# A change to a kernel

A Trainium2 kernel in raw Bass. Each change is traced through the code before it is run; then its result is given, and at the end why.

## The inputs

From the reference program:

~~~python
D_MODEL = 1024
BATCH = 1
SEQ = 256
DEPTH = 2
GRID_W = 64
CTX_LEN = 256
N_MIXERS = 3
NORM_EPS = 1e-6
CHUNK = 64
GLA_HEADS = 4
GLA_KEY = D_MODEL // 2
GLA_VAL = D_MODEL
GLA_DK = GLA_KEY // GLA_HEADS
GLA_DV = GLA_VAL // GLA_HEADS
GLA_RANK = 16
GLA_GATE_NORM = 16.0
GLA_IN = 2 * GLA_KEY + 2 * GLA_VAL + 2 * GLA_RANK
RW_HEAD = 64
RW_HEADS = D_MODEL // RW_HEAD
RW_DECAY_LORA = 64
RW_A_LORA = 64
RW_G_LORA = 160
RW_GN_EPS = 64e-5
MB_INNER = 2 * D_MODEL
MB_HEADDIM = 64
MB_HEADS = MB_INNER // MB_HEADDIM
MB_GROUPS = 4
MB_HPG = MB_HEADS // MB_GROUPS
MB_STATE = 128
MB_BC = MB_GROUPS * MB_STATE
MB_CONV_W = 5
MB_CONV_CH = MB_INNER + 2 * MB_BC
MB_IN = 2 * MB_INNER + 2 * MB_BC + 2 * MB_HEADS
D_FF = 2816
N_EXPERTS = 8
TOP_K = 2
D_FF_EXPERT = 3584
N_GLA = len(range(0, DEPTH, N_MIXERS))
N_RWKV = len(range(1, DEPTH, N_MIXERS))
N_MAMBA = len(range(2, DEPTH, N_MIXERS))
N_DENSE = len(range(0, DEPTH, 2))
N_MOE = len(range(1, DEPTH, 2))
~~~

The reference program's inputs, by name, type and shape:

~~~text
x: float32 [1, 256, 1024]
c: float32 [1, 1024]
ctx: float32 [1, 256, 1024]
c_ctx: float32 [1024]
mod_w: float32 [2, 1024, 6144]
mod_b: float32 [2, 6144]
norm_g: float32 [2, 4, 1024]
gla_w_in: float32 [1, 1024, 3104]
gla_w_g2: float32 [1, 2, 16, 512]
gla_b_g: float32 [1, 2, 512]
gla_norm_g: float32 [1, 256]
gla_w_out: float32 [1, 1024, 1024]
rw_mu: float32 [1, 6, 1024]
rw_w_rkv: float32 [1, 3, 1024, 1024]
rw_w_o: float32 [1, 1024, 1024]
rw_w0: float32 [1, 2, 1024]
rw_w1: float32 [1, 2, 1024, 64]
rw_w2: float32 [1, 2, 64, 1024]
rw_a0: float32 [1, 2, 1024]
rw_a1: float32 [1, 2, 1024, 64]
rw_a2: float32 [1, 2, 64, 1024]
rw_g1: float32 [1, 1024, 160]
rw_g2: float32 [1, 160, 1024]
rw_k_k: float32 [1, 1024]
rw_k_a: float32 [1, 1024]
rw_r_k: float32 [1, 16, 64]
rw_ln_g: float32 [1, 1024]
rw_ln_b: float32 [1, 1024]
mb_w_in: float32 [0, 1024, 5184]
mb_conv_w: float32 [0, 5, 3072]
mb_conv_b: float32 [0, 3072]
mb_dt_bias: float32 [0, 2, 32]
mb_a_log: float32 [0, 2, 32]
mb_d: float32 [0, 32]
mb_norm_g: float32 [0, 2048]
mb_w_out: float32 [0, 2048, 1024]
ff_w_gu: float32 [1, 1024, 5632]
ff_w_d: float32 [1, 2816, 1024]
moe_router: float32 [1, 1024, 8]
moe_w_gu: float32 [1, 8, 1024, 7168]
moe_w_d: float32 [1, 8, 3584, 1024]
~~~

## The kernel

This version passes the check below. Parts that the changes do not touch are left out, as marked.

~~~python
import concourse.bass as bass
from concourse import mybir
from contextlib import ExitStack
import itertools
import numpy as np
F32 = mybir.dt.float32
ALU = mybir.AluOpType
ACT = mybir.ActivationFunctionType
AX = mybir.AxisListType
P = 128
D = 1024
KT = D // P
SEG = 256
TOK = 2 * SEG
CH = 64
NCH = TOK // CH
EPS = 1e-6
GH, GDK, GDV, GRANK = 4, 128, 256, 16
# ... lines 19 to 56 left out
VEC = {}
# ... lines 58 to 60 left out
        VEC[_name] = _n * P + _row
        _row += _rows
HP = D // P
SC = SEG // CH
GW = 64
# ... lines 66 to 68 left out
NE, FE = 8, 3584
# ... lines 70 to 89 left out
GCOLS = 896
GT_N = GCOLS // P
GROUPS = FE // GCOLS
BLOCK = GCOLS // 2
# ... lines 94 to 100 left out
def hybrid_backbone(nc, A, out):
    ctx = ExitStack()
    with ctx:
# ... lines 104 to 109 left out
        ring_arena = sb("ring_arena", RING * SLOT + ARENA)
        ring, arena = ring_arena[:, 0:RING * SLOT], ring_arena[:, RING * SLOT:]
        vecs = sb("vecs", 3 * P)
# ... lines 113 to 126 left out
        def at(off, *dims):
            n = 1
            for d in dims:
                n *= d
            assert off + n <= ARENA, (off, n)
            v = arena[:, off:off + n]
            if len(dims) == 2:
                return v.rearrange("p (a b) -> p a b", a=dims[0])
            if len(dims) == 3:
                return v.rearrange("p (a b c) -> p a b c", a=dims[0], b=dims[1])
            return v
# ... lines 138 to 173 left out
        RR = at(14336, SC, HP, CH)
        YY = at(22528, SC, HP, CH)
        XX = at(16384, KT, SEG)
        KD = [at(16384, SC, HP, CH), KEY]
# ... lines 178 to 184 stand in the diff
        G1 = at(30464, SEG)
        G2 = masks2[0:GRK - P, 0:SEG]
        LW1_LAT, LA1_LAT = (v.rearrange("p (k n) -> p k n", k=KT) for v in (sq, ntmp))
        LW2_LAT, LA2_LAT = at(22528, D), at(23552, D)
# ... lines 189 to 192 left out
        EYES = EYE2.unsqueeze(1).to_broadcast([P, HP, CH])
# ... lines 194 to 201 left out
        WORK = []
# ... lines 203 to 205 left out
        for d in range(2):
            WORK.append({name: double(8 * d + 2 * n) for n, name in enumerate(("AI0", "AI1", "Z0", "ZT"))})
            WORK[d].update(zip(RING_NAMES, ring_tiles[16 + d::2]))
            WORK[d].update(zip(ARENA_NAMES, arena_tiles[d::2]))
            WORK[d]["ST"] = X[:, :, CH * d:CH * d + CH]
        V_TOK = [by_pair(std[:, :]), by_pair(rstd[:, :])] + [X[:, :, CH * (2 + n):CH * (2 + n) + CH] for n in range(2)]
        U1 = sqn[:, :].rearrange("p (c a b) -> p c a b", c=SC, a=HP)
# ... lines 213 to 264 left out
        S = {n: sem(n) for n in (
            "x_in vec_in small_in consts zeroed "
            "ff_mm x_t x_t_out vec_t vec_out csil csil_zero mod_mm mod_copy mod_sel mod_add mod_out "
            "sq_ready sq_used std_ready nt_ready h_ready post_done "
            "pj pj_out gla_prep_v gla_prep_s kd_t kd_t_out "
            "att att_out att_m sup snew sinter y_out fn_sq fn_ss fn_std fn_done "
# ... lines 271 to 286 left out
        def turned_tiles():
            for c in range(GT_N):
                lo = c * P
                while lo < c * P + P:
                    hi = min(c * P + P, lo - lo % BLOCK + BLOCK)
                    yield c, lo // BLOCK, lo % BLOCK, slice(lo - c * P, hi - c * P)
                    lo = hi
# ... lines 294 to 343 left out
        dv_s = [sem(f"scan_dve{d}") for d in range(2)]
# ... lines 345 to 355 left out
        def cols256(w, n, width=256):
# ... lines 357 to 372 left out
        for name, col, r, at_pj, tiles in (("gla_v", 1024, 1, 13, 4), ("gla_r", 2048, 2, 33, 2)):
            for i, v in enumerate(cols256(w_in_gla[:, col:col + 1024], 4)):
                stream(f"{name}{i}", [v], "pj", at_pj + tiles * i, tiles)
# ... lines 376 to 391 left out
        PROJ_END = [49 + 50, 49 + 50 + 60]
        KEY_PJ = [p + 34 for p in PJ1]
        MIX_DONE = [PJ1[sg] + n for sg, ns in enumerate(((1, 18, 42, 50), (1, 18, 42, 50, 58, 60))) for n in ns]
        for sg in range(2):
# ... lines 396 to 401 left out
        PE_STEPS, DV_STEPS, AC_STEPS, FR_STEPS = [], [], [], []
        for lat in range(2):
# ... lines 404 to 410 left out
        class Steps:
            def __init__(self, steps, sems):
                self.steps, self.sems = steps, sems
            def value(self, lat, i, name):
                n = len(self.steps[lat])
                return SC * len(self.steps[0]) * lat + i * n + self.steps[lat].index(name) + 1
            def before(self, lat, i):
                return SC * len(self.steps[0]) * lat + i * len(self.steps[lat])
        PES, DVS, ACS, FRS = Steps(PE_STEPS, pe_s), Steps(DV_STEPS, dv_s), Steps(AC_STEPS, ac_s), Steps(FR_STEPS, fr_s)
# ... lines 420 to 428 left out
        def _(sp):
# ... lines 430 to 459 left out
            def gate_up(e, n, units, first=True):
                for u in units:
                    g, half, kp = u // 8, u // 4 % 2, u % 4
                    col = half * FE + GCOLS * g
                    src = gu[e, 256 * kp:256 * kp + 256, col:col + GCOLS].rearrange("(k p) n -> p k n", p=P)
                    sp.wait_ge(S["gu_used"], GU_UNITS * n + u + 1)
                    sp.dma_start(gu_slots[u % GU_RING].rearrange("p (k n) -> p k n", k=2), src).then_inc(gu_in[u % GU_RING], 16)
            def down(e, n, units, first=True):
                for u in units:
                    src = wd[e, SEG * u:SEG * u + SEG, :].rearrange("(k p) n -> p k n", p=P)
# ... lines 470 to 506 left out
        def _(pool):
# ... lines 508 to 535 left out
            for q in range(2):
# ... lines 537 to 556 left out
                for m in range(6):
                    h, b, nb = 2 ** m, 2 ** (m + 1), CH // 2 ** (m + 1)
                    for w in range(2):
                        cols = LM[m][w].rearrange("p (n z) -> p n z", z=b)
                        link(g.memset(cols[rows, :, (0 if w == 0 else h):(h if w == 0 else b)], 0.0))
                        lo = h if w == 1 else 0
# ... lines 563 to 565 left out
            for sg in range(2):
# ... lines 567 to 569 left out
                w1, a1, w2, a2 = ((LW1, LA1, LW2, LA2), (LW1_LAT, LA1_LAT, LW2_LAT, LA2_LAT))[sg]
# ... lines 571 to 610 left out
        def _(pe):
# ... lines 612 to 729 left out
            pe.wait_ge(S["pj_out"], tile[0])
# ... lines 731 to 807 left out
            for q in range(FQ):
# ... lines 809 to 815 left out
                ff_product("p1", q, "b", quarter(q, 0, 0), H2[:, 0:4, 0:SEG], True,
                           None if q else lambda k: pe.wait_ge(S["h_ready"], KT + k + 1))
                ff_product("p2", q, "a", quarter(q, 0, 1), H2[:, 4:8, 0:SEG], True,
                           None if q else lambda k: pe.wait_ge(S["h_ready"], KT + k + 5))
# ... lines 820 to 833 left out
            pe.wait_ge(S["mod_add"], 4)
            pe.wait_ge(S["ff_hid"], len(FF_DVE))
            last = FT // 2 - 1
            for half in range(2):
                for i in range(last + 1):
# ... lines 839 to 841 left out
                    for j in range(KT):
                        cols = slice(SEG * (j % 2), SEG * (j % 2) + SEG)
# ... lines 844 to 861 left out
            jn = [0]
            def mix(sg):
                pe.wait_ge(S["mix_ready"], jn[0] + 1)
                jn[0] += 1
                return MIXED[jn[0] - 1]
            def hidden(w, cols, src):
                b = next_bank()
                for k in range(KT):
                    ins = T.matmul(b[0:cols, 0:SEG], w[:, k, :], src[:, k, :], start=(k == 0), stop=(k == KT - 1))
                ins.then_inc(S["pj"], 1)
            def segment(sg):
# ... lines 873 to 880 stand in the diff
                        for p in range(HP):
                            T.matmul(next_bank()[:, 0:SEG], w2[CH * d:CH * d + CH, p * P:p * P + P],
                                     hid[CH * d:CH * d + CH, :], start=True, stop=True).then_inc(S["pj"], 1)
                            if sg == 0 and hid is AL and d == 1:
                                stat(6, p, SEG)
                    if sg == 0 and hid is WL:
                        mod_select(4, ps[6])
                project(first[f"rw_k{sg}"], mix(sg), SEG, 4)
                pe.wait_ge(S["mod_add"], 5)
                def key_norms(n):
                    for p in ((0,), (1, 2), (3, 4), (5, 6), (7,), (), (), ())[n]:
                        pe.wait_ge(S["k_sq"], HP * sg + p + 1)
                        if p >= 2 or sg:
                            pe.wait_ge(S["kn_max"], HP * sg + p - 1)
                        T.matmul(ps[6 + p % 2][:, 0:SEG], HEAD_ONES[:, :], sq[:, (p % 2) * TOK:(p % 2) * TOK + SEG],
                                 start=True, stop=True).then_inc(S["kn_mm"], 1)
                project(first[f"rw_v{sg}"], mix(sg), SEG, 4, key_norms)
                if sg:
                    src = mix(sg)
                    for i in range(4):
                        project(first[f"rw_r{i}"], src, SEG, 1)
                        if i == 0:
                            pe.wait_ge(S["kn_max"], 2 * HP)
                        for k in (2 * i, 2 * i + 1):
# ... lines 905 to 915 stand in the diff
                for p in range(HP):
                    for r in range(2):
                        x = rhs[rows[r], p, :]
                        ins = T.matmul(bank[rows[1 - r if cross and p >= HP // 2 else r], p, 0:x.shape[-1]],
# ... lines 920 to 922 left out
            def raw(d, g):
                pe.wait_ge(fr_s[d], FRS.value(g // SC, g % SC, "A"))
                heads(d, 0, pick(AA[d], d, g), WORK[d][f"AI{g % 2}"], True).then_inc(raw_pe[d], 1)
            def level(d, lat, i, l):
                w = WORK[d]
                if l == 0:
                    pe.wait_ge(zv_s[d], ZVS.value(lat, i, "t0"))
                    pe.wait_ge(bt_act[d], SC * lat + i + 1)
                    heads(d, 0, w["SL"], w["Z0"], True).then_inc(lv_s[d], 1)
                elif l < 5:
                    pe.wait_ge(zv_s[d], ZVS.value(lat, i, f"t{l}"))
                    pe.wait_ge(za_s[d], ZAS.value(lat, i, f"C{l - 1}"))
                    heads(d, 0, w["SL"], w["ZT"], True).then_inc(lv_s[d], 1)
                else:
                    pe.wait_ge(zv_s[d], ZVS.value(lat, i, "S5b"))
                    pe.wait_ge(za_s[d], ZAS.value(lat, i, "C4"))
                    pe.wait_ge(ac_s[d], ACS.value(lat, i, "W"))
                    if lat:
                        pe.wait_ge(dv_s[d], DVS.value(lat, i, "Mrk"))
                    heads(d, 1, w["S5"], w["ZT"][:, :, CH:2 * CH], True).then_inc(lv_s[d], 1)
            def scan(lat, i):
                w = WORK
                g = SC * lat + i
                AI = [w[d][f"AI{g % 2}"] for d in range(2)]
                KX = [pick(KD[d], d, g) for d in range(2)]
                V = [V_TOK[i], V_TOK[SC - 1 - i]]
                def levels(l):
# ... lines 950 to 955 stand in the diff
                levels(1)
                if i < 2:
                    for d in range(2):
                        pe.wait_ge(dv_s[d], DVS.value(lat, i, "Lak"))
                        heads(d, 1, VT[:, i if d == 0 else SC - 1 - i], EYES, True).then_inc(S["vt"], 1)
                if lat:
                    for d in range(2):
                        pe.wait_ge(dv_s[d], DVS.value(lat, i, "Lak"))
                        if i < 2:
                            pe.wait_ge(S["vt_out"], 4 + 2 * i + d + 1)
                        pe.wait_ge(fr_s[d], FRS.value(lat, i, "R"))
# ... lines 967 to 969 left out
                for d in range(2):
                    pe.wait_ge(dv_s[d], DVS.value(lat, i, "Mrb" if lat else "Lak"))
                    heads(d, 1, w[d]["Lak"], V[d], False, last=False).then_inc(pe_s[d], 1)
                levels(3)
                for d in range(2):
                    pe.wait_ge(pe_s[d], PES.value(lat, i, "LakV"))
                    heads(d, 1, AI[d][:, :, 0:CH], w[d]["ST"], True, first=False).then_inc(pe_s[d], 1)
                levels(4)
                if lat:
                    for d in range(2):
                        pe.wait_ge(ac_s[d], ACS.value(lat, i, "W"))
# ... lines 981 to 985 left out
                for d in range(2):
                    pe.wait_ge(za_s[d], ZAS.value(lat, i, "C5"))
                    heads(d, 1, w[d]["TT6"], w[d]["W"], False).then_inc(pe_s[d], 1)
                if lat:
                    for d in range(2):
                        pe.wait_ge(ac_s[d], ACS.value(lat, i, "SA"))
                        heads(d, 1, w[d]["ST"], w[d]["R"], False, last=False).then_inc(pe_s[d], 1)
                    for d in range(2):
                        pe.wait_ge(pe_s[d], PES.value(lat, i, "y0"))
                        heads(d, 1, V[d], w[d]["Mrk"], True, first=False, last=False)
                        heads(d, 1, w[d]["SA"], w[d]["Mrb"], True, first=False).then_inc(pe_s[d], 1)
                for d in range(2):
                    if lat:
                        pe.wait_ge(dv_s[d], DVS.value(lat, i, "y"))
                    else:
                        pe.wait_ge(ac_s[d], ACS.value(lat, i, "SA"))
# ... lines 1002 to 1016 stand in the diff
            for d in range(2):
                pe.wait_ge(dv_s[d], DVS.before(1, SC))
            def mean(p):
                T.matmul(in_chunks(mean_bank(p)), HEAD_ONES[:, :], YY[:, :, p, :], start=True, stop=True).then_inc(S["mean_mm"], 1)
            def gate(p):
                T.matmul(gate_bank(p), GW2A[:, p * P:p * P + P], G1[:, :], start=True, stop=False, skip_group_check=True)
# ... lines 1023 to 1026 left out
            for p in range(HP):
                pe.wait_ge(S["u_ready"], p + 1)
                T.matmul(in_chunks(bonus_bank(p)), HEAD_ONES[:, :], U1[:, :, p, :], start=True, stop=True).then_inc(S["b_mm"], 1)
# ... lines 1030 to 1048 left out
            for i in range(4):
                arrived(pe, first["rw_o"] + i)
                w = slot(first["rw_o"] + i, KT)
                for j in range(2):
# ... lines 1053 to 1063 left out
                    ins.then_inc(S["pj"], 1)
# ... lines 1065 to 1067 left out
            pe.wait_ge(S["pj_out"], tile[0])
# ... lines 1069 to 1076 left out
            pe.wait_ge(S["h_ready"], 5 * KT)
# ... lines 1078 to 1200 left out
        def _(act):
# ... lines 1202 to 1243 left out
            def empty(dst, func=ACT.Copy, rows=P, width=TOK, **kw):
                n = tile[0]
                tile[0] += 1
                act.wait_ge(S["pj"], n + 1)
                src = ps[n % 6][0:rows, 0:width]
                if len(dst.shape) == 3:
                    src = src.rearrange("p (c t) -> p c t", c=SC)
                C.activation(dst, src, func, **kw).then_inc(S["pj_out"], 1)
# ... lines 1252 to 1256 left out
            def prep(d, between):
# ... lines 1258 to 1260 left out
                for h in range(GH):
                    col = VEC["gla_b_g"] + GH * d + h
                    empty(LA[:, h, :], ACT.Identity, bias=vecs[:, col:col + 1])
                act.wait_ge(S["pj_out"], tile[0])
# ... lines 1265 to 1298 left out
                act.wait_ge(S["pj_out"], tile[0])
# ... lines 1300 to 1303 left out
            def ff_keep(n, q, after, reader):
# ... lines 1305 to 1307 left out
                C.copy(ff_kept(n, q), ff_bank("b", q)).then_inc(S["ff_sil"], 1)
# ... lines 1309 to 1312 left out
            act.wait_ge(S["h_ready"], 2 * KT)
# ... lines 1314 to 1349 left out
            def segment(sg):
                for hid, func, base, dst in ((WL, ACT.Tanh, "rw_w0", SG), (AL, ACT.Copy, "rw_a0", AA)):
                    empty(hid[:, :], func, width=SEG)
                    for d in range(2):
                        for p in range(HP):
                            col = VEC[base] + HP * d + p
# ... lines 1356 to 1359 left out
                if sg == 0:
                    root(6, SEG)
                    act.wait_ge(S["kam"], 1)
                    act.wait_ge(S["mix_ready"], 4)
                    act.wait_ge(S["pj_out"], tile[0])
                    for dst, a in ((KD[0], AA[0]), (KD_TMP, AA[1])):
                        for p in range(HP):
                            k = VEC["rw_k_a"] + p
                            C.activation(dst[:, :, p, :], a[:, :, p, :], ACT.Identity, scale=vecs[:, k:k + 1],
# ... lines 1369 to 1372 left out
                if sg == 0:
                    modulate(3, HS[1], 1, 0, (1,))
                for p in range(HP):
                    n = tile[0]
                    act.wait_ge(S["pj"], n + 1)
                    if p >= 2:
                        act.wait_ge(S["kn_mm"], HP * sg + p - 1)
                    col = VEC["rw_k_k"] + p
                    C.activation(sq[:, (p % 2) * TOK:(p % 2) * TOK + SEG], ps[n % 6][:, 0:SEG], ACT.Square,
                                 scale=vecs[:, col:col + 1]).then_inc(S["k_sq"], 1)
                    empty(pairs(KEY, p), width=SEG)
# ... lines 1384 to 1390 left out
                for p in range(HP):
                    empty(pairs(VT, p), width=SEG)
                if sg:
                    act.wait_ge(S["mix_ready"], 10)
                    for p in range(HP):
# ... lines 1396 to 1402 stand in the diff
            def scan(lat, i):
                w = WORK
                g = SC * lat + i
                def level_out(l):
                    for d in range(2):
                        act.wait_ge(zv_s[d], ZVS.value(lat, i, f"S{l + 1}" if l < 4 else "S5b"))
                        half = slice(0 if l < 4 else CH, 2 * CH)
                        C.copy(w[d]["ZT"][:, :, half], scan_banks(d, 0)[:, :, half]).then_inc(za_s[d], 1)
                level_out(0)
                for d in range(2):
                    act.wait_ge(pe_s[d], PES.value(lat, i, "PK"))
                    C.copy(w[d]["Kt"], scan_banks(d, 1)[:, :, CH:2 * CH]).then_inc(ac_s[d], 1)
                level_out(1)
                if i < 2:
                    for d in range(2):
                        act.wait_ge(S["vt"], 4 * lat + 2 * i + d + 1)
                        C.copy(V_TOK[i if d == 0 else SC - 1 - i], scan_banks(d, 1)[:, :, 0:CH]).then_inc(S["vt_out"], 1)
                level_out(2)
                level_out(3)
                for d in range(2):
                    act.wait_ge(pe_s[d], PES.value(lat, i, "W"))
                    C.activation(w[d]["W"], scan_banks(d, 1)[:, :, 0:CH], ACT.Copy, scale=-1.0).then_inc(ac_s[d], 1)
                level_out(4)
                for d in range(2):
                    act.wait_ge(lv_s[d], LVS.value(lat, i, "L5"))
                    act.wait_ge(pe_s[d], PES.before(lat, i))
                    C.activation(w[d]["TT6"], scan_banks(d, 1)[:, :, 0:CH], ACT.Copy, scale=-1.0).then_inc(za_s[d], 1)
                for d in range(2):
                    act.wait_ge(pe_s[d], PES.value(lat, i, "SA"))
                    C.copy(w[d]["SA"], scan_banks(d, 1)[:, :, 0:CH]).then_inc(ac_s[d], 1)
                if i < SC - 1:
                    removal_turned(g + 1)
            def removal_turned(g):
# ... lines 1436 to 1444 stand in the diff
                    C.activation(WORK[d]["S5"], EYES, ACT.Copy, scale=-1.0).then_inc(S["ident_z"], 1)
                for d in range(2):
# ... lines 1447 to 1454 stand in the diff
                    act.wait_ge(dv_s[d], DVS.before(sg, SC))
            for p in range(HP):
                act.wait_ge(S["mean_sub"], p + 1)
                act.wait_ge(S["b_mm"], HP)
# ... lines 1459 to 1463 left out
            for p in range(HP):
                act.wait_ge(S["b_out"], p + 1)
                col = VEC["rw_ln_b"] + p
                C.activation(pairs(VT, p), pairs(VT, p), ACT.Identity, bias=vecs[:, col:col + 1]).then_inc(S["ln_b"], 1)
            for k in range(KT):
                empty(O3[:, k, :], width=SEG)
                act.wait_ge(S["pj_out"], tile[0])
# ... lines 1471 to 1474 left out
            for n in range(4):
                act.wait_ge(S["h_tm"], n + 1)
                C.copy(HTM[:, n // 2, 512 * (n % 2):512 * (n % 2) + 512], ps[6 + n % 2][:, :]).then_inc(S["h_tm_out"], 1)
            act.wait_ge(S["sel"], 1)
            C.activation(EXL[:, :, :], EXL[:, :, :], ACT.Exp).then_inc(S["ex_out"], 1)
            for q in range(4):
                t, h = q // 2, q % 2
                act.wait_ge(S["res_t"], q + 1)
                C.copy(X_TM[:, t, 2 * h:2 * h + 2, :],
                       ps[q][:, :].rearrange("p (k c) -> p k c", k=2)).then_inc(S["res_out"], 1)
            for h in range(2):
                act.wait_ge(S["gain_mm"], h + 1)
                C.copy(GAIN_ROW[h], ps[6 + h][:, :]).then_inc(S["gain_out"], 1)
            def down_out(n, whole):
                act.wait_ge(S["wd_used"], WD_RING + WD_UNITS * n)
                for h in range(2):
                    rows = slice(0, P) if whole else slots_at(h, CAPS[max(n - 1, 0)])
                    C.copy(YS[rows, 512 * h:512 * h + 512], ps[6 + h][rows, :]).then_inc(S["yd_out"], 1)
            def slots(bank, tiles, cap):
                return bank[:, 0:tiles * CAP].rearrange("p (a b) -> p a b", a=tiles)[:, :, 0:cap]
            def item(n, first, cap):
                for q in range(2):
                    act.wait_ge(S["xg"], 2 * n + q + 1)
                    C.copy(XG[:, 4 * q:4 * q + 4, 0:cap], slots(ps[4 + q], 4, cap)).then_inc(S["xg_out"], 1)
# ... lines 1499 to 1508 left out
                C.copy(PWT[rows, :], ps[4][rows, 0:SEG]).then_inc(S["pwt_out"], 1)
# ... lines 1510 to 1527 left out
        def _(dve):
# ... lines 1529 to 1537 left out
            def normalise(n, m, src, width):
                get_rstd(n, width)
                for k in range(KT):
                    if KT * m + k >= 2:
                        dve.wait_ge(S["h_ready"], KT * m + k - 1)
# ... lines 1543 to 1656 left out
            for h in range(GH):
# ... lines 1658 to 1667 left out
                Vv.tensor_tensor(ATT[:, h % 2, :], ATT[:, h % 2, :], ATB[:, :], ALU.add).then_inc(S["att_m"], 1)
# ... lines 1669 to 1696 left out
            def weight_sums(q):
# ... lines 1698 to 1702 left out
                signed("s1", q, ff_wsum(1, q), a21, a22, ALU.add)
# ... lines 1704 to 1708 left out
            def summed(name, q, i, j, bank, kept, after, keep_name):
                dve.wait_ge(S["ff_mm"], FF_PE[after, q])
                dve.wait_ge(S["ff_sil"], FF_ACT[keep_name, q])
                signed(name, q, ff_out(HID if q % 2 else SIL, q, i, j), ff_bank(bank, q), ff_kept(kept, q), ALU.add)
            def gated(name, q, i, j, source):
                dve.wait_ge(S["ff_sil"], FF_ACT["g" + name[1:], q - 1])
                if source is None:
                    dve.wait_ge(S["ff_hid"], FF_DVE["c" + name[1:], q])
# ... lines 1717 to 1726 stand in the diff
            signed("t4", 0, TSUM[3], b21, TSUM[1], ALU.subtract)
            for q in range(FQ + 1):
                if q:
                    summed("c12", q - 1, 0, 1, "c", 2, "p3", "u2")
# ... lines 1731 to 1747 left out
                    Vv.tensor_copy(csil[2], csil[1]).then_inc(S["csil"], 1)
            post_half(0)
            jn = [0]
            def minus(out_, a, b):
# ... lines 1752 to 1795 stand in the diff
                        post_half(1)
                    if j == 3:
                        if sg == 0:
                            sums(0)
                            add_bias(4, ps[6])
                            link(post_gains(1, 0))
                            normalise(6, 3, X[:, :, tok_cols(1)], SEG)
                            dve.wait_ge(S["rates"], 2 * HP)
                            grown((AA[0], AA[1], KD[0], KD_TMP), 0)
                        keys(sg)
                if sg:
                    rates(1)
# ... lines 1808 to 1813 stand in the diff
                else:
                    directions(0)
            def sums(sg):
                dve.wait_ge(S["pj_out"], PJ1[sg] + 17)
                for d in range(2):
                    for c in range(SC):
# ... lines 1820 to 1822 left out
                        Vv.tensor_tensor_scan(v, chunk_reset[:, :], v, 0.0, ALU.mult, ALU.add).then_inc(S["sums"], 1)
            def rates(sg):
                dve.wait_ge(S["mix_ready"], 4 + 6 * sg)
                dve.wait_ge(S["pj_out"], KEY_PJ[sg])
                for dst, a in ((KD[0], AA[0]), (KD_TMP, AA[1])):
                    for p in range(HP):
                        k = VEC["rw_k_a"] + p
                        ins = Vv.tensor_scalar(dst[:, :, p, :], a[:, :, p, :], vecs[:, k:k + 1], KAM[:, p:p + 1], ALU.mult, ALU.add)
                link(ins)
            def grown(tensors, sg):
                for n, v in enumerate(tensors):
                    dve.wait_ge(S["e3"], 2 * sg + n % 2 + 1)
                    ins = Vv.tensor_tensor(flat4(v), flat4(v), flat4(E3[n % 2]), ALU.mult)
                    if sg:
                        ins.then_inc(S["keys_b"], 1)
                if sg == 0:
                    link(ins)
            def blank():
                dve.wait_ge(S["masks1"], N_MASKS)
                Vv.tensor_scalar(KAM[:, :], vecs[:, VEC["rw_k_a"]:VEC["rw_k_a"] + HP], -1.0, 1.0,
                                 ALU.mult, ALU.add).then_inc(S["kam"], 1)
                for d in range(2):
                    Vv.memset(WORK[d]["ST"], 0.0).then_inc(S["st_zero"], 1)
                    for l in range(5):
                        ins = Vv.tensor_tensor(LM[l][d], LM[l][d], EYE2, ALU.add)
# ... lines 1848 to 1854 stand in the diff
                    front(d, SC * sg)
            def directions(sg):
                dve.wait_ge(S["pj_out"], KEY_PJ[sg] + HP)
                dve.wait_ge(S["kn_done"], HP * (sg + 1))
                for v, by in ((AA[0], KK), (AA[1], KK), (KD[0], KEY), (KEY, KD_TMP)):
                    ins = Vv.tensor_tensor(flat4(v), flat4(v), flat4(by), ALU.mult)
                    if sg == 0:
                        ins.then_inc(S["keys_b"], 1)
                    if sg == 0 and v is AA[1]:
                        fronts(0)
                if sg:
                    link(ins)
            def keys(sg):
                for p in range(HP + 1):
                    if p < HP:
                        q = slice((p % 2) * TOK, (p % 2) * TOK + SEG)
# ... lines 1871 to 1874 left out
                    if p >= 1:
                        o = p - 1
                        q = slice((o % 2) * TOK, (o % 2) * TOK + SEG)
# ... lines 1878 to 1881 left out
                        dve.wait_ge(S["pj_out"], KEY_PJ[sg] + o + 1)
                        col = VEC["rw_k_k"] + o
# ... lines 1884 to 1896 left out
            def reading(d, g):
                Vv.tensor_tensor(WORK[d]["R"], pick(RR, d, g), pick(SG[d], d, g), ALU.mult).then_inc(fr_s[d], 1)
            def level_mask(d, lat, i, l, src):
                w = WORK[d]
                Vv.tensor_tensor(w["S"], src, over(LM[l][d]), ALU.mult).then_inc(zv_s[d], 1)
            def level_turn(d, lat, i, l):
                w = WORK[d]
                dve.wait_ge(zv_s[d], ZVS.value(lat, i, f"S{l}"))
                Vv.transpose(flat2(w["SL"]), flat2(w["S"])).then_inc(zv_s[d], 1)
            def start(g):
                lat, i = g // SC, g % SC
                Z0 = [WORK[d]["Z0"][:, :, 0:CH] for d in range(2)]
# ... lines 1909 to 1911 left out
                for d in range(2):
                    dve.wait_ge(zv_s[d], ZVS.value(lat, i, "Z0a"))
                    Vv.tensor_tensor(Z0[d], Z0[d], EYES, ALU.add).then_inc(zv_s[d], 1)
                for d in range(2):
                    dve.wait_ge(zv_s[d], ZVS.value(lat, i, "Z0b"))
# ... lines 1917 to 1919 left out
            def scan(lat, i):
                w = WORK
                g = SC * lat + i
                def masked(d, name, mask):
                    dve.wait_ge(pe_s[d], PES.value(lat, i, "PK" if name == "Lak" else name))
                    Vv.tensor_tensor(w[d][name], scan_banks(d, 1)[:, :, 0:CH], over(mask), ALU.mult).then_inc(dv_s[d], 1)
                for l in range(1, 5):
                    for d in range(2):
                        dve.wait_ge(lv_s[d], LVS.value(lat, i, f"L{l - 1}"))
                        level_mask(d, lat, i, l, scan_banks(d, 0)[:, :, 0:CH])
                    for d in range(2):
                        level_turn(d, lat, i, l)
                    if l == 1:
# ... lines 1933 to 1938 stand in the diff
                                masked(d, "Mrb", INCL[d])
                    if l == 3 and i < SC - 1:
                        for d in range(2):
                            front(d, g + 1)
                for d in range(2):
                    dve.wait_ge(lv_s[d], LVS.value(lat, i, "L4"))
                    lo, hi = slice(0, CH // 2), slice(CH // 2, CH)
                    for r in range(2):
                        at_rows = [slice(CH * r, CH * r + CH // 2), slice(CH * r + CH // 2, CH * r + CH)]
                        Vv.transpose(w[d]["S5"][at_rows[1 - d], :, (lo, hi)[d]],
                                     scan_banks(d, 0)[at_rows[d], :, (hi, lo)[d]]).then_inc(zv_s[d], 1)
                if lat:
                    for d in range(2):
# ... lines 1952 to 1957 stand in the diff
                        y = pick(YY, d, i)
                        Vv.tensor_tensor(y, y, scan_banks(d, 1)[:, :, 0:CH], ALU.add).then_inc(dv_s[d], 1)
                        if i < SC - 1:
                            reading(d, g + 1)
                for d in range(2):
                    st = w[d]["ST"]
                    dve.wait_ge(pe_s[d], PES.value(lat, i, "U"))
                    Vv.tensor_tensor(st, st, scan_banks(d, 1)[:, :, 0:CH], ALU.add).then_inc(dv_s[d], 1)
                    last = CH - 1 if d == 0 else 0
                    dve.wait_ge(dv_s[d], DVS.value(lat, i, "U"))
# ... lines 1968 to 1986 stand in the diff
            for d in range(2):
                dve.wait_ge(dv_s[d], DVS.before(1, SC))
            for p in range(HP):
                dve.wait_ge(S["mean_mm"], 2 * (p // 2) + 2)
                Vv.scalar_tensor_tensor(YY[:, :, p, :], in_chunks(mean_bank(p)), -1.0 / CH, YY[:, :, p, :],
                                        ALU.mult, ALU.add).then_inc(S["mean_sub"], 1)
# ... lines 1993 to 1997 left out
            for p in range(HP):
                y, gc = YY[:, :, p, :], VEC["rw_ln_g"] + p
                dve.wait_ge(S["spread"], 2 * (p // 2) + 2)
                link(Vv.scalar_tensor_tensor(y, y, vecs[:, gc:gc + 1], in_chunks(spread_bank(p)), ALU.mult, ALU.mult))
                dve.wait_ge(S["ln_b"], p + 1)
                link(Vv.tensor_tensor(y, y, VT[:, :, p, :], ALU.add))
# ... lines 2004 to 2096 left out
            def turned_out(n, g):
# ... lines 2098 to 2100 left out
                for h in range(2):
                    whole = HX[:, t0 + (mid + 1) * h:t0 + (mid + 1) * h + mid, 0:CH]
                    lo = CH * (0 if h == 0 else mid + 1 - 4)
                    Vv.tensor_copy(whole, ps[1 + 2 * h][:, lo:lo + mid * CH].rearrange("p (a b) -> p a b", a=mid))
                    Vv.tensor_copy(HX[slots_at(h, CH), t0 + mid, 0:CH], turned_at(mid, h)[slots_at(h, CH), :]).then_inc(S["hh"], 1)
            def hidden(n, first, cap):
                for g in range(GROUPS):
                    dve.wait_ge(S["sil"], 2 * GROUPS * n + 2 * g + 2)
                    dve.wait_ge(S["gu_used"], GU_RING + GU_UNITS * n + 8 * g + 8)
                    t0 = GT_N * g
                    if first and cap == CH:
                        Vv.tensor_tensor(HID_TM, HID_TM, ps[2][:, 0:BLOCK], ALU.mult).then_inc(S["hid_tm"], 1)
                        add_out(n, g)
                        turned_out(n, g)
                        continue
                    for b, t1, tiles in ((2, 0, 4), (3, 4, 3)):
                        Vv.tensor_tensor(HX[:, t0 + t1:t0 + t1 + tiles, 0:cap], SX[:, t1:t1 + tiles, 0:cap],
                                         ps[b][:, 0:tiles * CAP].rearrange("p (a b) -> p a b", a=tiles)[:, :, 0:cap],
                                         ALU.mult).then_inc(S["hh"], 1)
                    if first:
                        add_out(n, g)
# ... lines 2122 to 2181 left out
~~~

## The check

Each version is built for the chip and then run in the instruction-level simulator with its race detector on. The run must end, and the outputs must be finite and agree with the reference within bounds. A version can fail by a data race, a semaphore race, a deadlock, NaN or inf, wrong values, a read of memory that it has not written, or a refusal by the build. The simulator fills memory that was never written with NaN and refuses most reads of bytes that still belong to an earlier tile.

## Change 1, to the kernel above

~~~diff
--- before.py
+++ after.py
@@ -178,7 +178,7 @@
         KD_TMP = at(18432, SC, HP, CH)
         HS = [at(18432, KT, SEG), at(14336, KT, SEG)]
         XJ = [at(20480 + 2048 * n, KT, SEG) for n in range(2)]
-        MIXED = [XJ[0], XJ[1], XJ[0], XJ[1], XJ[0], HS[0], XJ[0], HS[0], XJ[0], XJ[1]]
+        MIXED = [XJ[0], XJ[1], XJ[0], XJ[1], at(0, KT, SEG), HS[0], XJ[0], HS[0], XJ[0], XJ[1]]
         WL, AL = at(24576, SEG), at(24832, SEG)
         LW1, LA1, LG1 = at(25088, KT, P), at(26112, KT, P), at(27136, KT, GRK)
         LW2, LA2 = at(28416, D), at(29440, D)
@@ -873,8 +873,12 @@
                 if sg == 0:
                     pe.wait_ge(S["mod_copy"], 5)
                 pe.wait_ge(S["lora_in"], 16 * 6 * (sg + 1))
-                for w1, w2, hid in (((LW1, LW2, WL), (LA1, LA2, AL)), ((LW1_LAT, LW2_LAT, WL), (LA1_LAT, LA2_LAT, AL)))[sg]:
-                    hidden(w1, P, mix(sg))
+                for n, (w1, w2, hid) in enumerate((((LW1, LW2, WL), (LA1, LA2, AL)),
+                                                   ((LW1_LAT, LW2_LAT, WL), (LA1_LAT, LA2_LAT, AL)))[sg]):
+                    src = mix(sg)
+                    if sg:
+                        pe.wait_ge(dv_s[n], DVS.value(0, SC - 1, "U"))
+                    hidden(w1, P, src)
                     pe.wait_ge(S["pj_out"], tile[0])
                     pe.wait_ge(S["std_ready"], 6)
                     for d in range(2):
@@ -905,11 +909,11 @@
                             mod_step(5, k, ps[6])
                     src = mix(sg)
                     pe.wait_ge(S["rw_small"], 16)
-                    hidden(LG1[:, :, 0:P], P, src)
                     hidden(LG1[:, :, P:GRK], GRK - P, src)
                     mod_select(5, ps[6])
                 pe.wait_ge(S["pj_out"], tile[0])
                 pe.wait_ge(S["kn_done"], HP * (sg + 1))
+                return src
             rows = [slice(0, CH), slice(CH, P)]
             def heads(d, half, lhs, rhs, cross, first=True, last=True):
                 bank = scan_banks(d, half)
@@ -950,6 +954,9 @@
                     for d in range(2):
                         level(d, lat, i, l)
                 levels(0)
+                if i == 0:
+                    pe.wait_ge(S["mod_add"], 5 + lat)
+                    pe.wait_ge(S["pj_out"], tile[0])
                 for d in range(2):
                     pe.wait_ge(dv_s[d], DVS.before(lat, i))
                     heads(d, 1, KX[d], AI[d], True).then_inc(pe_s[d], 1)
@@ -1002,15 +1009,16 @@
                     heads(d, 1, w[d]["Kt"], V[d], True, last=False)
                     heads(d, 1, w[d][f"Bt{g % 2}"], w[d]["SA"], True, first=False).then_inc(pe_s[d], 1)
             for sg in range(2):
-                segment(sg)
+                gate_src = segment(sg)
                 if sg == 0:
                     pe.wait_ge(S["st_zero"], 2)
                 pe.wait_ge(S["keys_b"], 4 * sg + 2)
                 pe.wait_ge(S["ident_a"], 2 * (sg + 1))
                 for d in range(2):
                     raw(d, SC * sg)
+                if sg:
+                    hidden(LG1[:, :, 0:P], P, gate_src)
                 pe.wait_ge(S["ident_z"], 6 * (sg + 1))
-                pe.wait_ge(S["mod_add"], 5 + sg)
                 pe.wait_ge(S["keys_b"], 4 * (sg + 1))
                 for i in range(SC):
                     scan(sg, i)
@@ -1396,7 +1404,7 @@
                         empty(pairs(RR, p), width=SEG)
                     act.wait_ge(S["mod_mm"], 6 * KT)
                     C.copy(mod_rows[5], ps[6][:, :]).then_inc(S["mod_copy"], 1)
-                    empty(G1[:, :], ACT.Sigmoid, width=SEG)
+                    edges()
                     empty(G2, ACT.Sigmoid, rows=GRK - P, width=SEG)
                 act.wait_ge(S["pj_out"], tile[0])
                 act.wait_ge(S["kn_done"], HP * (sg + 1))
@@ -1436,9 +1444,10 @@
                 for d in range(2):
                     act.wait_ge(zv_s[d], ZVS.value(g // SC, g % SC, "Z0a"))
                     C.copy(WORK[d][f"Bt{g % 2}"], scan_banks(d, 0)[:, :, CH:2 * CH]).then_inc(bt_act[d], 1)
+            def edges():
+                for d in range(2):
+                    C.copy(WORK[d]["AI0"][:, :, CH:2 * CH], EYES).then_inc(S["ident_a"], 1)
             def identities():
-                for d in range(2):
-                    C.copy(WORK[d]["AI0"][:, :, CH:2 * CH], EYES).then_inc(S["ident_a"], 1)
                 for d in range(2):
                     C.copy(WORK[d]["Z0"][:, :, CH:2 * CH], EYES).then_inc(S["ident_z"], 1)
                 for d in range(2):
@@ -1447,8 +1456,12 @@
                     C.copy(WORK[d]["AI1"][:, :, CH:2 * CH], EYES).then_inc(S["ident_z"], 1)
             for sg in range(2):
                 segment(sg)
+                if sg == 0:
+                    edges()
                 identities()
                 removal_turned(SC * sg)
+                if sg:
+                    empty(G1[:, :], ACT.Sigmoid, width=SEG)
                 for i in range(SC):
                     scan(sg, i)
                 for d in range(2):
@@ -1717,10 +1730,11 @@
                     source = ff_out(HID, q, i, j)
                 signed(name, q, ff_out(HID, q, i, j), source, ff_out(SIL, q, i, j), ALU.mult)
             weight_sums(0)
-            dve.wait_ge(S["h_ready"], 2 * KT)
+            dve.wait_ge(S["h_ready"], KT + 4)
             b11, b12, b21, b22 = (H2[:, 4 * kh:4 * kh + 4, SEG * t:SEG * t + SEG] for kh in range(2) for t in range(2))
             signed("t1", 0, TSUM[0], b12, b11, ALU.subtract)
             dve.wait_ge(S["ff_hid"], FF_DVE["t1"])
+            dve.wait_ge(S["h_ready"], 2 * KT)
             signed("t2", 0, TSUM[1], b22, TSUM[0], ALU.subtract)
             signed("t3", 0, TSUM[2], b22, b12, ALU.subtract)
             dve.wait_ge(S["ff_hid"], FF_DVE["t2"])
@@ -1752,44 +1766,47 @@
                 link(Vv.tensor_tensor(out_, a, b, ALU.subtract))
             def negated(out_, a):
                 link(Vv.tensor_scalar(out_, a, -1.0, None, ALU.mult))
-            def shift(sg):
-                hs = HS[sg]
-                if sg == 0:
-                    lo, hi = slice(0, KT // 2), slice(KT // 2, KT)
-                    minus(XX[:, lo, 1:SEG], hs[:, lo, 0:SEG - 1], hs[:, lo, 1:SEG])
-                    negated(XX[:, lo, 0:1], hs[:, lo, 0:1])
-                    minus(XX[:, hi, 0:SEG - 1], hs[:, hi, 1:SEG], hs[:, hi, 0:SEG - 1])
-                    negated(XX[:, hi, SEG - 1:SEG], hs[:, hi, SEG - 1:SEG])
-                    return
-                for k in range(4):
-                    g, h = (v[:, k, :].rearrange("p (r c) -> p r c", c=GW) for v in (XX, hs))
-                    if k < 2:
+            def shift_context():
+                hs, lo, hi = HS[0], slice(0, KT // 2), slice(KT // 2, KT)
+                minus(XX[:, lo, 1:SEG], hs[:, lo, 0:SEG - 1], hs[:, lo, 1:SEG])
+                negated(XX[:, lo, 0:1], hs[:, lo, 0:1])
+                minus(XX[:, hi, 0:SEG - 1], hs[:, hi, 1:SEG], hs[:, hi, 0:SEG - 1])
+                negated(XX[:, hi, SEG - 1:SEG], hs[:, hi, SEG - 1:SEG])
+            def shift_latent(n):
+                hs = HS[1]
+                if n < 4:
+                    g, h = (v[:, n, :].rearrange("p (r c) -> p r c", c=GW) for v in (XX, hs))
+                    if n < 2:
                         minus(g[:, :, 1:GW], h[:, :, 0:GW - 1], h[:, :, 1:GW])
                         negated(g[:, :, 0:1], h[:, :, 0:1])
                     else:
                         minus(g[:, :, 0:GW - 1], h[:, :, 1:GW], h[:, :, 0:GW - 1])
                         negated(g[:, :, GW - 1:GW], h[:, :, GW - 1:GW])
-                minus(XX[:, 4:6, GW:SEG], hs[:, 4:6, 0:SEG - GW], hs[:, 4:6, GW:SEG])
-                negated(XX[:, 4:6, 0:GW], hs[:, 4:6, 0:GW])
-                minus(XX[:, 6:8, 0:SEG - GW], hs[:, 6:8, GW:SEG], hs[:, 6:8, 0:SEG - GW])
-                negated(XX[:, 6:8, SEG - GW:SEG], hs[:, 6:8, SEG - GW:SEG])
+                elif n == 4:
+                    minus(XX[:, 4:6, GW:SEG], hs[:, 4:6, 0:SEG - GW], hs[:, 4:6, GW:SEG])
+                    negated(XX[:, 4:6, 0:GW], hs[:, 4:6, 0:GW])
+                else:
+                    minus(XX[:, 6:8, 0:SEG - GW], hs[:, 6:8, GW:SEG], hs[:, 6:8, 0:SEG - GW])
+                    negated(XX[:, 6:8, SEG - GW:SEG], hs[:, 6:8, SEG - GW:SEG])
+            def mixed(sg, j):
+                n = jn[0]
+                jn[0] += 1
+                if n >= 2:
+                    dve.wait_ge(S["pj"], MIX_DONE[n - 2])
+                for k in range(KT):
+                    col = VEC["rw_mu"] + KT * j + k
+                    ins = Vv.scalar_tensor_tensor(MIXED[n][:, k, :], XX[:, k, :], vecs[:, col:col + 1], HS[sg][:, k, :],
+                                                  ALU.mult, ALU.add)
+                ins.then_inc(S["mix_ready"], 1)
             def segment(sg):
                 if sg == 0:
                     normalise(4, 2, X[:, :, tok_cols(0)], SEG)
-                dve.wait_ge(S["h_ready"], KT * (3 + sg))
-                shift(sg)
-                for j in (1, 4, 2, 3, 0, 5)[:4 + 2 * sg]:
-                    n = jn[0]
+                    dve.wait_ge(S["h_ready"], KT * 3)
+                    shift_context()
+                for j in (1, 4, 2, 3, 0, 5)[sg:4 + 2 * sg]:
                     if sg and j == 3:
                         sums(1)
-                    jn[0] += 1
-                    if n >= 2:
-                        dve.wait_ge(S["pj"], MIX_DONE[n - 2])
-                    for k in range(KT):
-                        col = VEC["rw_mu"] + KT * j + k
-                        ins = Vv.scalar_tensor_tensor(MIXED[n][:, k, :], XX[:, k, :], vecs[:, col:col + 1], HS[sg][:, k, :],
-                                                      ALU.mult, ALU.add)
-                    ins.then_inc(S["mix_ready"], 1)
+                    mixed(sg, j)
                     if j == 4 and sg == 0:
                         mod_copy(4, ps[1])
                         blank()
@@ -1808,6 +1825,13 @@
                     directions(1)
                     link(Vv.tensor_tensor(flat4(U1), flat4(KD[0]), flat4(KD[1]), ALU.add))
                     grown((AA[0], AA[1], KD[0], KD[1]), 1)
+                    fronts(1)
+                    dve.wait_ge(S["pj_out"], PROJ_END[1] - 2)
+                    for d in range(2):
+                        reading(d, SC)
+                    for p in range(HP):
+                        u, k = U1[:, :, p, :], VEC["rw_r_k"] + p
+                        Vv.scalar_tensor_tensor(u, u, vecs[:, k:k + 1], RR[:, :, p, :], ALU.mult, ALU.mult).then_inc(S["u_ready"], 1)
                     add_bias(5, ps[6])
                     link(pre_gains(1, 1))
                     link(post_gains(1, 1))
@@ -1848,7 +1872,7 @@
                 link(ins)
                 dve.wait_ge(S["st_zero"], 2)
             def fronts(sg):
-                dve.wait_ge(S["pj"], PROJ_END[sg] - sg)
+                dve.wait_ge(S["pj"], PROJ_END[sg] - 2 * sg)
                 dve.wait_ge(S["kn_done"], HP * (sg + 1))
                 dve.wait_ge(S["e2"], 2 * (sg + 1))
                 for d in range(2):
@@ -1933,6 +1957,11 @@
                         for d in range(2):
                             dve.wait_ge(ac_s[d], ACS.value(lat, i, "Kt"))
                             masked(d, "Lak", STRICT[d])
+                        if lat == 0 and i == SC - 1:
+                            dve.wait_ge(S["h_ready"], KT * 4)
+                    if lat == 0 and i == SC - 1:
+                        for n in ((0,), (1, 2), (3, 4), (5,))[l - 1]:
+                            shift_latent(n)
                     if l == 2:
                         if lat:
                             for d in range(2):
@@ -1952,6 +1981,8 @@
                         masked(d, "Mrk", INCL[d])
                 if i < SC - 1:
                     start(g + 1)
+                elif lat == 0:
+                    mixed(1, 1)
                 if lat:
                     for d in range(2):
                         dve.wait_ge(pe_s[d], PES.value(lat, i, "y"))
@@ -1968,19 +1999,11 @@
                     Vv.tensor_tensor(st, st, pick(SG[d], d, g)[:, :, last:last + 1].to_broadcast([P, HP, CH]), ALU.mult).then_inc(dv_s[d], 1)
             for sg in range(2):
                 segment(sg)
-                if sg:
-                    fronts(1)
-                dve.wait_ge(S["pj_out"], PROJ_END[sg])
+                dve.wait_ge(S["pj_out"], PROJ_END[sg] - sg)
                 dve.wait_ge(S["keys_b"], 4 * (sg + 1))
-                if sg:
-                    for d in range(2):
-                        reading(d, SC)
-                if sg:
-                    for p in range(HP):
-                        u, k = U1[:, :, p, :], VEC["rw_r_k"] + p
-                        Vv.scalar_tensor_tensor(u, u, vecs[:, k:k + 1], RR[:, :, p, :], ALU.mult, ALU.mult).then_inc(S["u_ready"], 1)
                 start(SC * sg)
                 if sg:
+                    dve.wait_ge(S["pj"], PROJ_END[1])
                     link(Vv.memset(YY[:, :, :, :], 0.0))
                 for i in range(SC):
                     scan(sg, i)
~~~

### Trace

**Step 1. The hunks in order.**
- 1: `MIXED[4]` moves from `XJ[0]` (20480) to `at(0, KT, SEG)`, arena columns 0–2047.
- 2: the PE's latent LoRA loop gains `dv_s[n]` waits before `hidden`.
- 3: the `LG1[:, :, 0:P]` product leaves `segment`, which now returns `src`.
- 4: PE `scan` at i = 0 waits on `mod_add` and `pj_out` after `levels(0)`.
- 5: that product goes after `raw`; the old `mod_add` wait goes.
- 6–8: ACT `edges()` is split out of `identities`; the `G1` evacuation moves behind `removal_turned`.
- 9: a shorter `h_ready` wait before `t1`.
- 10: `shift` is split; `mixed` becomes a function; latent j = 1 leaves `segment(1)`.
- 11, 15: `fronts(1)`, `reading`, and the `U1` products move before `add_bias(5)`.
- 12: the `fronts` wait becomes `PROJ_END[sg] - 2 * sg`.
- 13, 14: `shift_latent` and `mixed(1, 1)` run inside the last context scan.
- 15 also gives the `YY` memset a `pj` wait.

**Step 2. Mix numbering.** Context uses n = 0..3 for j = 1, 4, 2, 3. `mixed(1, 1)` is n = 4, and `(1,4,2,3,0,5)[1:6]` gives 4, 2, 3, 0, 5 as n = 5..9. The PE takes `mix` ten times in the same order, and ACT's `mix_ready` 4 and 10 stand. For n = 4 the wait is `MIX_DONE[2]`, long met. The counts agree.

**Step 3. Does `XX` overwrite live data?** `XX` and `KD[0]` are both at 16384. At i = 3 `KD[0]` is read by `heads(d, 1, KX[d], AI[d], True)`, whose completion is the PK step. DVE's l = 1 branch waits on `Kt` (itself behind PK) and PK for both d before `shift_latent(0)`. `front(d, g + 1)` is skipped at i = 3. The tuple `((0,), (1, 2), (3, 4), (5,))` at l = 1..4 covers n = 0..5 once. `HS[1]` is guarded by `h_ready` ≥ 4·KT, produced through ACT's `modulate(3, HS[1], ...)` in `segment(0)`, so no cycle arises. Each `minus` and `negated` passes through `link`.

**Step 4. What lives at column 0?** `mixed(1, 1)` is issued before the final `pick(SG[d], d, g)[..., last:last + 1]` multiply of that scan. Were column 0 `SG[0]`, that multiply would read mixed tokens and be wrong. The definitions of `SG`, `AA`, `KK`, `KEY` and `VT` are left out. `AA` would be safe: `raw` for g = 3 has finished, and latent `AA` is written only after `AL`, behind the `WL` product that reads the mix. `VT` would be safe too, because it is last read at i = 1. This stays open.

**Step 5. PSUM when the latent LoRA starts early.** `mix_ready` 5 now arrives before DVE has read U from `scan_banks(d, 1)`. The `WL` product is tile 99, bank 99 % 6 = 3, and its sixteen followers sweep banks 0–5. A `[P, 8, 128]` fp32 output is 4 KiB, so each scan pair takes two banks and the four pairs fill all eight. The PE waits `dv_s[0]` at U first. Half 0 of both directions is finished by then: the PE waited for C5, which ACT issues after its half-0 copies and which follows S5b, DVE's last half-0 read. If banks 6 and 7 are d = 1, half 1, the PE touches them in the latent `segment` only with `key_norms`, `mod_step` and `mod_select`, after `dv_s[1]`. The definition of `scan_banks` is left out, but under that layout the waits suffice. `ST`'s later multiply touches no PSUM.

**Step 6. The moved gate product.** Totals: `PROJ_END[1]` = 159, the r tiles end at 157, G2 is tile 157 (`pj` 158, bank 1), and G1 is tile 158 (bank 2). ACT evacuates G2 and then G1, in step with its `tile[0]`. `segment` waits `pj_out` ≥ 158 before `raw`. Is bank 2 in half 0, where `raw` has just written? With pairs laid out (0,0), (0,1), (1,0), (1,1), bank 2 belongs to (0,1), and the first half-1 use, PK, stands behind the new `pj_out` ≥ 159. With halves outermost it would be `raw(1)`'s bank. The placement of the wait after `levels(0)` only makes sense for the first layout; the line itself is hidden. `ps[6]`, read by `add_bias(5)`, is likewise released by `mod_add` ≥ 6 before PK.

**Step 7. Can the new order deadlock?** The PE goes raw, G1 product, `ident_z`, `levels(0)`, then `pj_out` 159. ACT goes `identities`, `removal_turned(4)` (needs Z0a), then G1. DVE reaches `start(4)` after `pj_out` ≥ 158 and `keys_b` ≥ 8; none of that needs G1. `levels(0)` needs `t0` and `bt_act`, both ahead of G1. `add_bias(5)` stands in DVE's `segment(1)`, and nothing the PE does before `mod_select(5)` waits on `fronts(1)`. No cycle is visible.

**Step 8. `gate_src` lifetime.** `MIXED[9]` = `XJ[1]` at 22528 is also `YY`. The memset waits `pj` ≥ 159, the increment of the moved product, so it closes. `LG1` (27136–28415) is also read later; `arena_tiles` is left out. The old code let `fronts` start at 158, with the second `LG1` product still reading across the same range, so a front write there would have collided before too.

**Step 9. `edges()` early.** ACT writes `AI0[:, :, CH:2*CH]` in the ring after eight `RR` evacuations and `mod_mm` ≥ 6·KT, so the r weights and modulation steps are finished. `ident_a` reaches 2 then 4, as the PE expects; `ident_z` still gets 6 per segment.

**Step 10. `fronts(1)` at `pj` ≥ 157 instead of 158.** The old 158 came from a product issued after the last `mod_step(5, k, ps[6])`; 157 is the last r tile, which `mod_step` for k = 6, 7 follows. If those two steps read weights in a ring slot that `front` writes, DVE and PE would race. ACT's `edges` is covered by `mod_mm`; `fronts` has only `kn_done` and `e2`, both possibly earlier. `mod_step`, the slot layout and `front` are left out. This is a real gap in ordering, with an unknown address overlap.

**Step 11. Data order in the moved DVE block.** `U1` is written through `link` before the products. `reading` and the `U1` products read `RR` after `pj_out` ≥ 157, the last `RR` tile. `grown` increments `keys_b` without `link`, yet `fronts(0)` likewise follows `AA[1]`'s multiply directly, and the PE's `raw` takes `AA` behind `keys_b` ≥ 6. Which operands `front` reads is hidden.

**Step 12. `t1`.** `b11` and `b12` are `H2[:, 0:4]`, complete at `h_ready` KT + 4, the same numbering the PE's `KT + k + 1` uses. `t2` is the first reader of `b22`, behind 2·KT.

**Step 13. Weighing.** Every printed dependency closes with a matching wait. Two hidden addresses remain: column 0 (wrong values if `SG[0]`) and the modulation weights against `front`'s ring tiles (a data race). The second ranks first among possible faults. The riskiest visible access is the early latent product into scan banks, closed by `pe.wait_ge(dv_s[n], DVS.value(0, SC - 1, "U"))`. The forecast is a pass, with a data race as the main alternative.

Verdict before the run: it passes the check (chance of passing: 64 in 100).

### Result

The version failed with a data race.

~~~text
RaceCondition: Single-core race (core 0)
WRITE(ring_arena) without proper synchronization with prior op READ(ring_arena) which is PE instruction #4036, but this WRITE is only synchronized with PE instructions through #4031.
Prior Instruction I-8155 :  PE Matmult wait:S[w_in2]>=352 out=[dt.float32@banks_set+3072:[[4096, 32], [1, 512]]] in=[dt.float32@ring_arena_set+4096:[[44288, 128], [1, 512]], dt.float32@masks2_set+224:[[256, 128], [1, 32]]] start_tensor_calc=False stop_tensor_calc=True tile_size=(128, 32) tile_position=(0, 0) 
Current Instruction I-19959 : DVE TensorCopy out=[dt.float32@ring_arena_set+4159:[[44288, 128], [128, 8]]] in=[dt.float32@ring_arena_set+13887:[[44288, 128], [64, 8]]]  update:S[scan_front1]++1
~~~

## Trying a fix

Step 10 found it: PE #4036, waiting on w_in2, is likely a late `mod_step(5, k, ps[6])` reading ring columns from 4096; `front`'s scan_front1 copy writes from 4159. `pj` ≥ 157 covers only #4031; 158 also covers every `mod_step` and the G2 product.

~~~diff
--- before.py
+++ after.py
@@ -1873,5 +1873,5 @@
                 dve.wait_ge(S["st_zero"], 2)
             def fronts(sg):
-                dve.wait_ge(S["pj"], PROJ_END[sg] - 2 * sg)
+                dve.wait_ge(S["pj"], PROJ_END[sg] - sg)
                 dve.wait_ge(S["kn_done"], HP * (sg + 1))
                 dve.wait_ge(S["e2"], 2 * (sg + 1))
~~~

The increment to 158 belongs to the `LG1[:, :, P:GRK]` product, which the PE issues after all `mod_step(5, ...)` products, so their reads end before `front` writes. That product needs nothing from `fronts(1)`, so no cycle arises. What remains is that `fronts(1)` still precedes `add_bias(5)`: if `mod_rows[5]` or `LG1` shares columns with a front tile, a second race would show. The placement of `mod_rows[5]` is hidden, but the surrounding reuse makes an overlap less likely. Chance of passing: 80 in 100.

The patched version failed with a data race.

~~~text
RaceCondition: Single-core race (core 0)
WRITE(ring_arena) without proper synchronization with prior op READ(ring_arena) which is DVE instruction #818, but this WRITE is only synchronized with DVE instructions through #814.
Prior Instruction I-19953 : DVE TensorTensor wait:S[e3]>=4 out=[dt.float32@ring_arena_set+14336:[[44288, 128], [1, 2048]]] in=[dt.float32@ring_arena_set+14336:[[44288, 128], [1, 2048]], dt.float32@ring_arena_set+40704:[[44288, 128], [1, 2048]]] op=AluOpType.mult  update:S[keys_b]++1
Current Instruction I-19962 : DVE TensorTensor wait:S[pj_out]>=157 out=[dt.float32@ring_arena_set+40960:[[44288, 128], [1, 512]]] in=[dt.float32@ring_arena_set+26624:[[44288, 128], [1, 512]], dt.float32@ring_arena_set+20480:[[44288, 128], [1, 512]]] op=AluOpType.mult  update:S[scan_front0]++1
~~~

### A second try, on top of the first

The first fault is gone: with `pj` at 158 the run passed I-19959, and a race it had hidden shows. The current instruction, I-19962, is `reading(0, SC)`: it waits for `pj_out` 157, updates scan_front0 and writes 512 columns from 40960. The prior one, #818, is the last product of `grown(..., 1)`, with `e3` at 4; its second input, `E3[1]`, spans 40704 to 42751, so the new R tile lies on it. That product only increments `keys_b`; DVE is synchronized through #814, just before the four products. Change 1 set this off: `reading` used to follow the linked gains and `keys_b` at 8, and now comes before both. A repair must wait for all four `grown` products, counted by `keys_b` 8. Placed before `fronts(1)`, the wait covers the front writes as well as both R tiles.

~~~diff
--- before.py
+++ after.py
@@ -1826,4 +1826,5 @@
                     link(Vv.tensor_tensor(flat4(U1), flat4(KD[0]), flat4(KD[1]), ALU.add))
                     grown((AA[0], AA[1], KD[0], KD[1]), 1)
+                    dve.wait_ge(S["keys_b"], 8)
                     fronts(1)
                     dve.wait_ge(S["pj_out"], PROJ_END[1] - 2)
~~~

Context brings `keys_b` to 4 and the four latent `grown` products bring it to 8, the last being #818, so the R write follows every read of `E3`. All eight increments come from DVE instructions issued earlier, so the wait cannot deadlock. The remaining risk is the moved G1 product: it still reads `LG1` while `start(4)` may write, and the work tile addresses are hidden. Another masked race there, or in the modulation rows, is possible. Chance of passing: 74 in 100.

The patched version passed the check.

The run confirms that both reported races are gone and no deadlock came; the patched version was not run on a chip. The waits cure both faults with more order than the messages ask: 158 also waits for the G2 product, and `keys_b` 8 holds back the `front` writes, though the second run raced only at `reading`. The E3[1] address stands in the second message, on the product whose second input is `E3[n % 2]`. The definitions of `mod_step` and `front` are left out, but the message puts #4036's output at column 3072, which is `ps[6]`, and of the products issued between counts 157 and 158 only `mod_step(5, k, ps[6])` writes there.

## Why change 1 failed

The first fault is a lowered count. The `LG1` product that used to make 158 stood behind all the `mod_step` calls, and DVE also ran `add_bias(5, ps[6])` before `fronts(1)`. The change lost both protections together.

The rule comes from the message and from the Trainium skill's overview: engines run in parallel, and unsynchronized access to the same memory is a real hazard. A chip could therefore load overwritten weights (not run).

The second fault has a rule of its own, which the race detector applied: program order on DVE does not count as a wait. A write onto bytes that an earlier compute instruction of that engine reads, made by an instruction that does not itself read those bytes, as here, needs a wait or an explicit drain; the wait is on a semaphore incremented by the earlier one or by an instruction ordered after it. The runs show what the detector asks; they do not show that a chip would go wrong at this write. Before the change, `dve.wait_ge(S["keys_b"], 4 * (sg + 1))` stood directly before `reading`. The change left that wait where it was and moved `reading` ahead of it.

The trace in hindsight. Step 10 found the first gap, then called the overlap unknown. Step 13 forecast a pass while saying "Every printed dependency closes with a matching wait", which step 10 contradicts.

Printed lines weighed against that. `WORK[d].update(zip(RING_NAMES, ring_tiles[16 + d::2]))` puts scan tiles in the weight ring. ACT waits `mod_mm` ≥ `6 * KT` before `edges()` writes `AI0`, as step 9 noted; `fronts(1)` had no equivalent left.

Step 11 checked what `reading` reads and missed what it writes. It saw that `grown` increments `keys_b` without `link`, but not that hunks 11 and 15 together moved `reading` from behind the `keys_b` wait to before it.

Step 8's `LG1` argument is weaker than it looks. The old count of 158 alone left the second `LG1` product unguarded, but `fronts(1)` also followed `add_bias(5, ps[6])`, which likely waited for `mod_select(5, ps[6])`, behind both products. The step also leaves out `reading` and ACT's `identities`, which may now run before the moved `LG1[:, :, 0:P]` product. The patched version keeps that order and passes the check.

Step 4's column 0 doubt is also unchanged in the patched version, and it passes the check.

To carry over. When a counting wait is lowered, list what the counted engine issues between the new count and the old one. Each access in that gap to memory that is used again behind the wait needs its order from somewhere else, if either of the two is a write. When a block moves ahead of a wait, check its writes as well as its reads against what that wait covered, on the same engine too.
